# A change to a kernel

A Trainium2 kernel in raw Bass. Each change is traced through the code before it is run; then its result is given, and at the end why.

## The inputs

From the reference program:

~~~python
D_MODEL = 1024
BATCH = 1
SEQ = 256
DEPTH = 1
DEC_BATCH = 8
DEC_SEQ = 1
PAST_LEN = 2048
PAGE_SIZE = 128
D_MIX = D_MODEL
D_GMLP = D_MIX // 2
D_LRU = D_MIX - D_GMLP
GMLP_GROUPS = 4
GMLP_GROUP_DIM = D_GMLP // GMLP_GROUPS
CHUNK = 128
LRU_HEADS = 8
LRU_HEAD_DIM = D_LRU // LRU_HEADS
CONV_W = 4
LRU_C = 8.0
N_EXPERTS = 32
TOP_K = 4
D_FF_EXPERT = D_MODEL
SWIGLU_LIMIT = 7.0
SWIGLU_ALPHA = 1.702
PLE_DIM = 256
EPS = 1e-6
D_IN = 2 * D_GMLP + 2 * D_LRU
kernel_name = "hymba_gmlp_rglru_moe_decode_step"
F32 = jnp.float32
_drawn_inputs = setup_inputs
def setup_inputs(seed: int = 0) -> dict:
    key = jax.random.key(seed)
    ks = iter(jax.random.split(key, 40))
    nrm = lambda shape, s=1.0: jax.random.normal(next(ks), shape, F32) * s
    gain = lambda shape: 1.0 + nrm(shape, 0.05)
    u = jax.random.uniform(next(ks), (DEPTH, D_LRU), F32, 0.9, 0.999)
    s_root = u ** (1.0 / LRU_C)
    lam = jnp.log(s_root) - jnp.log1p(-s_root)
    return {
        "x_prompt": nrm((BATCH, SEQ, D_MODEL)),
        "x_sample": nrm((DEC_BATCH, DEC_SEQ, D_MODEL)),
        "state_conv": nrm((DEPTH, DEC_BATCH, CONV_W - 1, D_LRU)),
        "state_lru": nrm((DEPTH, DEC_BATCH, D_LRU), 0.5),
        "p_prompt": nrm((DEPTH, BATCH, SEQ, PLE_DIM)),
        "p_sample": nrm((DEPTH, DEC_BATCH, DEC_SEQ, PLE_DIM)),
        "g_mix": gain((DEPTH, D_MODEL)),
        "w_in": nrm((DEPTH, D_MODEL, D_IN), D_MODEL ** -0.5),
        "g_v": gain((DEPTH, D_GMLP)),
        "w_s": nrm((DEPTH, GMLP_GROUPS, CHUNK, CHUNK), 0.5 * CHUNK ** -0.5),
        "b_s": 1.0 + nrm((DEPTH, GMLP_GROUPS, CHUNK), 0.1),
        "conv_w": nrm((DEPTH, CONV_W, D_LRU), CONV_W ** -0.5),
        "conv_b": nrm((DEPTH, D_LRU), 0.01),
        "w_a": nrm((DEPTH, LRU_HEADS, LRU_HEAD_DIM, LRU_HEAD_DIM), LRU_HEAD_DIM ** -0.5),
        "b_a": nrm((DEPTH, LRU_HEADS, LRU_HEAD_DIM), 0.01),
        "w_x": nrm((DEPTH, LRU_HEADS, LRU_HEAD_DIM, LRU_HEAD_DIM), LRU_HEAD_DIM ** -0.5),
        "b_x": nrm((DEPTH, LRU_HEADS, LRU_HEAD_DIM), 0.01),
        "lam": lam,
        "g_oa": gain((DEPTH, D_GMLP)),
        "g_ob": gain((DEPTH, D_LRU)),
        "w_out": nrm((DEPTH, D_MIX, D_MODEL), D_MIX ** -0.5),
        "g_ffn": gain((DEPTH, D_MODEL)),
        "w_r": nrm((DEPTH, D_MODEL, N_EXPERTS), D_MODEL ** -0.5),
        "b_r": nrm((DEPTH, N_EXPERTS), 0.01),
        "w1": nrm((DEPTH, N_EXPERTS, D_MODEL, 2 * D_FF_EXPERT), D_MODEL ** -0.5),
        "b1": nrm((DEPTH, N_EXPERTS, 2 * D_FF_EXPERT), 0.01),
        "w2": nrm((DEPTH, N_EXPERTS, D_FF_EXPERT, D_MODEL), D_FF_EXPERT ** -0.5),
        "b2": nrm((DEPTH, N_EXPERTS, D_MODEL), 0.01),
        "g_ple": gain((DEPTH, D_MODEL)),
        "w_pg": nrm((DEPTH, D_MODEL, D_MODEL), D_MODEL ** -0.5),
        "b_pg": nrm((DEPTH, D_MODEL), 0.01),
        "w_pp": nrm((DEPTH, PLE_DIM, D_MODEL), PLE_DIM ** -0.5),
        "g_final": gain((D_MODEL,)),
    }
def setup_inputs(seed=0):
    import zlib
    import numpy as np
    out = dict(_drawn_inputs(seed))
    spreads = {}
    factors = {'b_a': 21.362,
     'b_x': 5.457,
     'b_r': 2.996,
     'b1': 8.0,
     'b2': 8.0,
     'g_ple': 8.0,
     'b_pg': 64.0}
    for name, (base, spread) in spreads.items():
        noise = np.random.default_rng([zlib.crc32(name.encode()), seed]).standard_normal(out[name].shape)
        drawn = base * np.exp(spread * noise) if base else spread * noise
        out[name] = __import__('jax').numpy.asarray(drawn.astype(out[name].dtype))
    for name, factor in factors.items():
        out[name] = (out[name] * factor).astype(out[name].dtype)
    return out
~~~

## The kernel

This version passes the check below. Parts that the changes do not touch are left out, as marked.

~~~python
from contextlib import ExitStack
import concourse.bass as bass
from concourse import mybir
ALU = mybir.AluOpType
ACT = mybir.ActivationFunctionType
AX = mybir.AxisListType
F32 = mybir.dt.float32
BF16 = mybir.dt.bfloat16
I32 = mybir.dt.int32
P = 128
VECTOR_ROWS = {"g_mix": (0, 8), "g_ffn": (8, 8), "g_ple": (16, 8), "conv_w": (24, 16), "conv_b": (40, 4),
               "lam": (44, 4), "b_a": (48, 4), "b_x": (52, 4), "g_oa": (56, 4), "g_ob": (60, 4)}
N_VECTOR_ROWS = 64
def decode_step(nc, a, out):
    SEQ, D = a["x_prompt"].shape[1:]
    NS = a["x_sample"].shape[0]
    DL = a["state_lru"].shape[2]
    NE, FF2 = a["w1"].shape[1], a["w1"].shape[3]
    FF = FF2 // 2
    PLE = a["w_pp"].shape[1]
    TAPS = a["conv_w"].shape[1]
    HEADS, HD = a["w_a"].shape[1], a["w_a"].shape[2]
    GROUPS = a["w_s"].shape[1]
# ... lines 24 to 27 left out
    T = SEQ + NS
    TILES = [(t, P) for t in range(SEQ // P)] + [(SEQ // P, NS)]
    NT = len(TILES)
    KD = D // P
    NB = DL // P
    HALF = 512
    assert D == 2 * HALF and FF == D and SEQ == 2 * P and GROUPS == NB and HD * 2 == P
    CAP = 64
    MAX_ROUNDS = -(-T // CAP)
    STEPS = NE * MAX_ROUNDS
    W1_SLOTS, W2_SLOTS = KD, FF // P // 2
    SLOTS = W1_SLOTS + W2_SLOTS
    MIX_ORDER, MIX_BANKS = (0, 2, 1), (0, 2, 4)
    GATE_ORDER, GATE_BANKS = (0, 2, 1), (6, 0, 2)
    TURN_BANKS = ((4, 5, 6, 7), (5, 6, 7, 0), (2, 3, 4, 5))
    PARTS = 3
    with ExitStack() as ctx:
        def sb(name, shape, dt=F32, stack=ctx):
            return stack.enter_context(nc.sbuf_tensor(name, shape, dt))
        def sem(name):
            return ctx.enter_context(nc.semaphore(name))
        bank = [ctx.enter_context(nc.psum_tensor(f"bank{i}", [P, HALF], F32)) for i in range(8)]
# ... lines 50 to 52 left out
        nT = sb("nT", [P, KD, T])
        b1_parts = sb("b1_parts", [P, FF2], BF16)
        ident = sb("ident", [P, P])
        head_sum = sb("head_sum", [P, NB, 2 * NB])
        group_sum = sb("group_sum", [P, GROUPS, GROUPS])
        ones_b = sb("ones_b", [P, P], BF16)
# ... lines 59 to 61 left out
        vecT = sb("vecT", [P, N_VECTOR_ROWS])
        pos = sb("pos", [P, NT, STEPS + 1])
        share = sb("share", [P, NT, STEPS + 1])
        eps_col = sb("eps_col", [P, 1])
        sumsq = sb("sumsq", [P, NT])
        squares = sb("squares", [P, 2])
        rms = sb("rms", [P, NT])
        rstd = sb("rstd", [P, NT])
# ... lines 70 to 72 left out
        xpad = sb("xpad", [P, NB, 3 + SEQ + 4 * NS], stack=early)
        conv = sb("conv", [P, NB, SEQ + 4 * NS], stack=early)
# ... lines 75 to 81 stand in the diff
        picked = sb("picked", [P, NT, NE], stack=mix)
        picked_b = sb("picked_b", [P, NT, NE], BF16, stack=mix)
# ... lines 84 to 86 left out
        cw = sb("cw", [P, NT, NE], stack=mix)
        lg_raw = sb("lg_raw", [P, NT, NE], stack=mix)
# ... lines 89 to 95 stand in the diff
        ug = sb("ug", [P, NB, T], stack=mix)
        rg = sb("rg", [P, NB, T], stack=mix)
# ... lines 98 to 101 left out
        vss = sb("vss", [P, NT, GROUPS], stack=mix)
        ws = sb("ws", [P, GROUPS, P], stack=mix)
        wsT = sb("wsT", [P, GROUPS, P], stack=mix)
        w00 = sb("w00", [P, GROUPS], stack=mix)
# ... lines 106 to 120 left out
        sb("under_router", [P, router_words], stack=moe)
        x_parts = sb("x_parts", [P, PARTS, 2, D], BF16, stack=moe)
        xs_parts = sb("xs_parts", [P, D], BF16, stack=moe)
        xs_mid = sb("xs_mid", [NS, D], BF16, stack=moe)
        pick = sb("pick", [P, NT, CAP], BF16, stack=moe)
        wpick = sb("wpick", [P, NT, 2 * CAP], stack=moe)
        wpickT = sb("wpickT", [P, T], stack=moe)
        b1_pick = sb("b1_pick", [P, CAP], BF16, stack=moe)
# ... lines 129 to 135 stand in the diff
        sig = sb("sig", [P, HALF], stack=moe)
        gu = sb("gu", [P, HALF], stack=moe)
# ... lines 138 to 141 left out
        gfin = sb("gfin", [P, D], stack=moe)
        moe.close()
        gate = hn
        y_out = x_parts[:].rearrange("p q t d -> p (q t d)").bitcast(F32).rearrange("p (t d) -> p t d", t=NT)
# ... lines 146 to 153 left out
        w_pp = ring[:, W1_SLOTS - 1, :].rearrange("p (k n) -> p k n", k=PLE // P)
# ... lines 155 to 167 left out
        p_in = sem("p_in")
        wpg_in = [sem(f"wpg_in{j}") for j in range(4)]
        wpp_in = sem("wpp_in")
        rows_in = sem("rows_in")
        stored = sem("stored")
# ... lines 173 to 219 left out
        ya_ready = sem("ya_ready")
# ... lines 221 to 234 left out
        moe_zeroed = sem("moe_zeroed")
# ... lines 236 to 250 left out
        y_ready = sem("y_ready")
        spread = sem("spread")
# ... lines 253 to 258 stand in the diff
        plebias_ready = sem("plebias_ready")
        plegate_ready = sem("plegate_ready")
# ... lines 261 to 263 left out
        y_final = sem("y_final")
        def vcol(name, k):
            return vecT[:, VECTOR_ROWS[name][0] + k:VECTOR_ROWS[name][0] + k + 1]
        def halves(n):
            return slice(n * HALF, (n + 1) * HALF)
        block = ctx.enter_context(nc.Block())
        @block.sync
        def _(sp):
            def load(dst, src, s, single_elements=False):
                sp.dma_start(dst, src, allow_slow_non_contiguous=single_elements).then_inc(s, 16)
# ... lines 274 to 293 left out
            sp.wait_ge(zeroed, 4)
# ... lines 295 to 306 left out
            sp.wait_ge(rows_turned, KD)
# ... lines 308 to 310 left out
            sp.wait_ge(y_ready, 1)
# ... lines 312 to 314 left out
            def load_slot(j, e):
                if j < W1_SLOTS:
                    src = a["w1"][0][bass.ds(e, 1)][:, j * P:(j + 1) * P, :].rearrange("e p n -> p (e n)")
                    sp.dma_start(ring[:, j, :], src).then_inc(slot_in[j], 16)
                else:
# ... lines 320 to 322 left out
                    sp.dma_start(ring[:, j, :].rearrange("p (q n) -> p q n", q=2), src).then_inc(slot_in[j], 16)
            for j in range(W1_SLOTS - 2):
                sp.wait_ge(z_made, NB * (j // 2 + 1))
                load_slot(j, 0)
            sp.wait_ge(vt_ready, NT)
            load(out["v_prompt"].rearrange("l b t d -> (l b t) d"), vt[:, 1, :], stored)
            load(out["v_sample"].rearrange("l b t d -> (l b t) d"), vt[0:NS, 2, :], stored)
            sp.wait_ge(news_taken, 1)
# ... lines 331 to 337 left out
            sp.wait_ge(z_made, 4 * NB)
            load(w_pp, a["w_pp"][0].rearrange("(k p) n -> p k n", p=P), wpp_in)
            load_slot(W1_SLOTS - 2, 0)
            sp.wait_ge(mixed_made, NT)
            for j in range(W1_SLOTS, SLOTS):
                load_slot(j, 0)
            sp.wait_ge(h_added, NT)
            sp.wait_ge(stored, 16 * 6)
            load(bpg[:], a["b_pg"][0].partition_broadcast(P), rows_in)
            load(gfin[:], a["g_final"].partition_broadcast(P), rows_in)
            sp.wait_ge(pw_made, NT)
            load_slot(W1_SLOTS - 1, 0)
            with sp.Fori(0, NE - 1) as e:
                for j in range(SLOTS):
                    sp.wait_ge(slots_free, e * SLOTS + j + 1)
                    load_slot(j, e + 1)
            sp.wait_ge(steps_ready, 1)
            more = sp.value_load(n_steps[0:1, 1:2], min_val=0, max_val=STEPS - NE)
            with sp.If(more > 0):
                with sp.Fori(0, more) as i:
                    for j in range(SLOTS):
                        sp.wait_ge(slots_free, (i + (NE - 1)) * SLOTS + j + 1)
                        load_slot(j, i % NE)
            for j in range(4):
                sp.wait_ge(slots_free, (more + (NE - 1)) * SLOTS + j + 1)
                load(w_pg[:, 2 * j:2 * j + 2, :],
# ... lines 364 to 374 stand in the diff
            def link(ins):
                pool_count[0] += 1
                ins.then_inc(pool_done, 1)
                pool.wait_ge(pool_done, pool_count[0])
            link(pool.memset(ident[:], 0.0))
            pool.affine_select(out=ident[:], in_=ident[:], compare_op=ALU.not_equal, fill=1.0, base=0,
# ... lines 381 to 405 left out
        def _(act):
            count = [0]
            def link(ins):
                count[0] += 1
                ins.then_inc(act_done, 1)
                act.wait_ge(act_done, count[0])
            def square_rows(t, rows, junk):
                link(act.activation(junk[0:rows, :], h[0:rows, t, :], ACT.Square, accum_out=sumsq[0:rows, t:t + 1]))
            def root_means():
                act.activation(rms[:], sumsq[:], ACT.Sqrt, bias=eps_col[:], scale=1.0 / D).then_inc(rms_ready, 1)
            def take_nT(stage, gain, banks):
                for k in range(1, KD, 2):
                    act.wait_ge(rows_turned, stage * KD + k + 1)
                    act.activation(nT[:, k, :], bank[banks[k % 4]][:, 0:T], ACT.Identity,
                                   scale=vcol(gain, k)).then_inc(nT_act, 1)
# ... lines 421 to 431 left out
            for blk in range(NB):
                z = bank[blk]
                act.wait_ge(z_made, blk + 1)
                act.activation(xpad[:, blk, 3:3 + SEQ], z[:, 0:SEQ], ACT.Copy).then_inc(z_taken, 1)
                act.activation(xpad[:, blk, 3 + SEQ:].rearrange("p (s k) -> p s k", k=4)[:, :, 3], z[:, SEQ:T],
                               ACT.Copy).then_inc(z_taken, 1)
            act.wait_ge(lam_abs_ready, 1)
            act.activation(lamt[:, 2, :], lamt[:, 1, :], ACT.Exp, scale=-1.0).then_inc(lam_exp_ready, 1)
            act.wait_ge(turned, 3)
            act.activation(wsT[:].rearrange("p g t -> p (g t)"), bank[7][:], ACT.Copy).then_inc(wsT_ready, 1)
            def take_gelu(dst, group, blocks):
                for blk in blocks:
                    act.wait_ge(z_made, group * NB + blk + 1)
                    act.activation(dst[:, blk, :], bank[blk][:, 0:T], ACT.Gelu_apprx_tanh).then_inc(z_taken, 2)
# ... lines 446 to 464 left out
            act.activation(th[:], th[:], ACT.Sqrt).then_inc(mult_ready, 1)
# ... lines 466 to 470 left out
            act.activation(vss[:], vss[:], ACT.Sqrt, bias=eps_col[:], scale=1.0 / P).then_inc(vrms_ready, 1)
            take_gelu(yb, 2, (3,))
            act.wait_ge(news_turned, 1)
            act.activation(news_rows[:], bank[7][0:36, :], ACT.Copy).then_inc(news_taken, 1)
            take_gelu(ug, 3, (0,))
            act.wait_ge(ybss_made, 1)
            act.activation(sums[:], bank[7][0:2 * NB, 0:T], ACT.Sqrt, bias=eps_col[0:2 * NB, :], scale=1.0 / HD
                           ).then_inc(ybrms_ready, 1)
            take_gelu(ug, 3, (1, 2, 3))
# ... lines 480 to 485 stand in the diff
                square_rows(t, TILES[t][1], junk1)
            take_nT(1, "g_ffn", TURN_BANKS[1])
# ... lines 488 to 490 left out
            def high_part(t, rows):
                act.wait_ge(hn_ready, NT + t + 1)
                act.activation(x_parts[0:rows, 0, t, :] if t < 2 else xs_parts[0:rows, :], hn[0:rows, t, :], ACT.Copy
                               ).then_inc(parts_h, 1)
# ... lines 495 to 504 stand in the diff
            act.wait_ge(xs_low_ready, 1)
# ... lines 506 to 514 stand in the diff
            for t in range(2):
                for m in range(2):
                    act.wait_ge(pw_made, t + 1)
                    act.activation(pw[:, t, halves(m)], bank[4 + 2 * t + m][:], ACT.Copy).then_inc(pw_ready, 1)
            for m in range(2):
                act.wait_ge(pw_made, NT)
                act.activation(pw[0:NS, 2, halves(m)], bank[1][32 * m:32 * m + NS, :], ACT.Copy).then_inc(pw_ready, 1)
            act.wait_ge(steps_ready, 1)
            n = act.value_load(n_steps[0:1, 0:1], min_val=NE, max_val=STEPS)
            with act.Fori(0, n) as i:
                act.wait_ge(gmin_ready, i + 1)
                act.activation(sig[:], gmin[:], ACT.Sigmoid, scale=ALPHA).then_inc(sig_ready, 1)
                act.wait_ge(act_turned, i + 1)
                act.activation(actT[:], bank[3][:], ACT.Copy).then_inc(actT_ready, 1)
                act.wait_ge(wpick_turned, i + 2)
# ... lines 530 to 546 stand in the diff
                                   accum_out=squares[0:rows, m:m + 1]).then_inc(squares_ready, 1)
                act.wait_ge(sumsq_ready, i + 1)
                act.activation(rms[0:rows, t:t + 1], sumsq[0:rows, t:t + 1], ACT.Sqrt, bias=eps_col[0:rows, :],
                               scale=1.0 / D).then_inc(rms_ready, 1)
        @block.vector
        def _(dve):
            count = [0]
            def link(ins):
                count[0] += 1
                ins.then_inc(dve_done, 1)
                dve.wait_ge(dve_done, count[0])
            dve.memset(eps_col[:], EPS).then_inc(zeroed, 1)
# ... lines 559 to 580 left out
            dve.tensor_copy(vecT[:], bank[0][:, 0:N_VECTOR_ROWS]).then_inc(vecT_ready, 1)
            def norm_rows():
                for t, rows in TILES:
                    dve.tensor_scalar(hn[0:rows, t, :], h[0:rows, t, :], rstd[0:rows, t:t + 1], None, ALU.mult
                                      ).then_inc(hn_ready, 1)
            def take_nT(stage, gain, banks):
                for k in range(0, KD, 2):
                    dve.wait_ge(rows_turned, stage * KD + k + 1)
                    dve.tensor_scalar(nT[:, k, :], bank[banks[k % 4]][:, 0:T], vcol(gain, k), None, ALU.mult
                                      ).then_inc(nT_dve, 1)
# ... lines 591 to 607 left out
            for blk in range(NB):
# ... lines 609 to 620 left out
                dve.scalar_tensor_tensor(out=xc[:, blk, SEQ:T], in0=sam[:, blk, :, k],
                                         scalar=vcol("conv_w", k * NB + blk),
                                         in1=conv[:, blk, SEQ:width].rearrange("p (s k) -> p s k", k=4)[:, :, k],
                                         op0=ALU.mult, op1=ALU.add).then_inc(xc_ready, 1)
# ... lines 625 to 665 left out
            for t, rows in TILES:
                dve.wait_ge(vsq_ready, t + 1)
                dve.tensor_reduce(vss[0:rows, t, :], vt[0:rows, t, :].rearrange("p (g d) -> p g d", g=GROUPS),
                                  AX.X, ALU.add).then_inc(vss_ready, 1)
# ... lines 670 to 672 left out
            dve.tensor_copy(news[:, :, 3 + 3 * NS:4 + 4 * NS], rg[:, :, SEQ - 1:T]).then_inc(news_ready, 1)
# ... lines 674 to 701 left out
            dve.reciprocal(sums[0:GROUPS, :], sums[0:GROUPS, :]).then_inc(yarstd_ready, 1)
            for g in range(GROUPS):
                dve.wait_ge(yarstd_made, g + 1)
                dve.scalar_tensor_tensor(out=ya[:, g, :], in0=ya[:, g, :], scalar=vcol("g_oa", g),
                                         in1=bank[4 + g][:, 0:T], op0=ALU.mult, op1=ALU.mult).then_inc(ya_ready, 1)
            for i, t in enumerate(MIX_ORDER):
                dve.wait_ge(mixed_made, i + 1)
                if t < 2:
                    for m in range(2):
                        ins = dve.tensor_tensor(h[:, t, halves(m)], bank[MIX_BANKS[t] + m][:], h[:, t, halves(m)],
                                                ALU.add)
                else:
                    for q in range(2):
                        for m in range(2):
                            r0 = 32 * (2 * q + m)
                            ins = dve.tensor_tensor(h[0:NS, 2, halves(m)], bank[MIX_BANKS[t]][r0:r0 + NS, :],
                                                    h[0:NS, 2, halves(m)], ALU.add)
# ... lines 719 to 728 stand in the diff
                ins = dve.scalar_tensor_tensor(out=lg[0:rows, t, 0:NE], in0=bank[1 + t][0:rows, 0:NE],
                                               scalar=rstd[0:rows, t:t + 1], in1=br_row[0:rows, :], op0=ALU.mult,
                                               op1=ALU.add)
# ... lines 732 to 734 left out
            dve.tensor_scalar(negmax[:], top[:, :, TOP_K], -1.0, None, ALU.mult).then_inc(negmax_ready, 1)
            for t in range(NT):
# ... lines 737 to 745 stand in the diff
            link(dve.reciprocal(exsum[:], exsum[:]))
            for t in range(NT):
                ins = dve.tensor_scalar(cw[:, t, :], cw[:, t, :], exsum[:, t:t + 1], None, ALU.mult)
            link(ins)
            for m in range(2):
                ins = dve.tensor_copy(wpick[:, :, CAP * m:CAP * m + NE], cw[:])
# ... lines 752 to 771 left out
            def make_b1_pick(step):
                dve.tensor_scalar(b1_pick[0:PARTS * NE, :], ones_b[0:PARTS * NE, 0:CAP],
                                  expert_pick[0:PARTS * NE, bass.ds(step, 1)], None, ALU.mult
                                  ).then_inc(b1_pick_ready, 1)
# ... lines 776 to 779 left out
            g0 = VECTOR_ROWS["g_ffn"][0]
            g_ffn_wide = vecT[:, g0:g0 + KD].unsqueeze(2).to_broadcast([P, KD, CAP])
            make_places(0)
            dve.wait_ge(consts, 3)
            make_pick(0)
            make_b1_pick(0)
# ... lines 786 to 792 stand in the diff
            link(dve.tensor_scalar(rounds[:, 1:MAX_ROUNDS], rounds[:, 1:MAX_ROUNDS], rounds[:, 0:1], None, ALU.is_lt))
            link(dve.tensor_reduce(rounds[:, 6:7], rounds[:, 1:MAX_ROUNDS], AX.X, ALU.add))
            dve.tensor_scalar(n_steps[:, 0:1], rounds[:, 6:7], float(NE), float(NE), ALU.mult, ALU.add)
            dve.tensor_scalar(n_steps[:, 1:2], rounds[:, 6:7], float(NE), None, ALU.mult).then_inc(steps_ready, 1)
            dve.wait_ge(parts_h, 6)
            dve.wait_ge(xs_low_ready, 1)
            dve.tensor_tensor(xs_parts[64:64 + NS, :], hn[0:NS, 2, :], xs_mid[:], ALU.subtract
# ... lines 800 to 803 left out
            def add_tile(t, rows, first_bank, products, added):
                dve.wait_ge(spread, products)
                dve.wait_ge(h_added, added)
                for m in range(2):
# ... lines 808 to 813 stand in the diff
                dve.wait_ge(gathered, i + 1)
                make_pick(i + 1)
                dve.wait_ge(slots_free, i * SLOTS + 1)
                for t, rows in TILES:
                    ins = dve.tensor_scalar(wpick[0:rows, t, :], slot_no[0:rows, :],
                                            pos[0:rows, t, bass.ds(i, 1)], share[0:rows, t, bass.ds(i, 1)],
                                            ALU.is_equal, ALU.mult)
                ins.then_inc(wpick_ready, 1)
                dve.wait_ge(gate_made, i + 1)
# ... lines 823 to 830 stand in the diff
                                         op1=ALU.mult).then_inc(gu_ready, 1)
# ... lines 832 to 844 stand in the diff
            dve.wait_ge(pw_ready, 2 * NT)
            for i, t in enumerate(GATE_ORDER):
                rows = TILES[t][1]
                for m in range(2):
                    dve.wait_ge(plegate_made, 2 * i + m + 1)
                    src = bank[GATE_BANKS[t] + m][:] if t < 2 else bank[GATE_BANKS[t]][32 * m:32 * m + NS, :]
                    ins = dve.scalar_tensor_tensor(out=gate[0:rows, t, halves(m)], in0=src,
                                                   scalar=rstd[0:rows, t:t + 1], in1=bpg[0:rows, halves(m)],
                                                   op0=ALU.mult, op1=ALU.add)
                    if t == 2:
                        link(ins)
                        ins = dve.scalar_tensor_tensor(out=gate[0:NS, t, halves(m)],
                                                       in0=bank[GATE_BANKS[t]][64 + 32 * m:64 + 32 * m + NS, :],
                                                       scalar=rstd[0:NS, t:t + 1], in1=gate[0:NS, t, halves(m)],
                                                       op0=ALU.mult, op1=ALU.add)
                    ins.then_inc(plebias_ready, 1)
                for m in range(2):
                    dve.wait_ge(plegate_ready, 2 * i + m + 1)
                    link(dve.tensor_tensor(gate[0:rows, t, halves(m)], gate[0:rows, t, halves(m)],
                                           pw[0:rows, t, halves(m)], ALU.mult))
                    dve.tensor_tensor(h[0:rows, t, halves(m)], gate[0:rows, t, halves(m)], h[0:rows, t, halves(m)],
                                      ALU.add).then_inc(h_final, 1)
                dve.wait_ge(squares_ready, 2 * i + 2)
                dve.tensor_tensor(sumsq[0:rows, t:t + 1], squares[0:rows, 0:1], squares[0:rows, 1:2], ALU.add
# ... lines 869 to 876 stand in the diff
                return pe.transpose(bank[banks[k % 4]][:, t * P:t * P + rows], src[0:rows, t, k * P:(k + 1) * P],
                                    ident[0:rows, 0:rows])
            def turn_chunk(src, stage, k, tiles):
                if k >= 4:
                    pe.wait_ge(nT_act if k % 2 else nT_dve, stage * (KD // 2) + (k - 4) // 2 + 1)
                for t in tiles:
                    ins = turn_tile(src, k, t, TILES[t][1], TURN_BANKS[stage])
                ins.then_inc(rows_turned, 1)
            def wait_nT(stage, k):
                pe.wait_ge(nT_act if k % 2 else nT_dve, stage * (KD // 2) + k // 2 + 1)
            pe.wait_ge(consts, 1)
            pe.wait_ge(vec_in, 16 * len(VECTOR_ROWS))
# ... lines 889 to 925 left out
            pe.wait_ge(consts, 3 + GROUPS)
# ... lines 927 to 965 left out
            for g in range(GROUPS):
# ... lines 967 to 971 left out
                for t in range(2):
                    pe.matmul(s[:, t * P:(t + 1) * P], vt[:, t, cols], wsT[:, g, :], start=False, stop=False,
                              skip_group_check=True)
                pe.matmul(s[:, SEQ:T], vt[0:NS, 2, cols], w00_diag[0:NS, g, :], start=False, stop=True,
                          skip_group_check=True).then_inc(s_made, 1)
            project(3 * NB + 3)
            def mixed(t, k, first, last):
                src = ya[:, k, :] if k < NB else yb[:, k - NB, :]
                for m in range(2):
                    ins = pe.matmul(bank[MIX_BANKS[t] + m][:], src[:, t * P:(t + 1) * P], w_out[:, k, halves(m)],
                                    start=first, stop=last)
                return ins
# ... lines 984 to 996 left out
            pe.wait_ge(yasq_ready, GROUPS)
            for g in range(GROUPS):
                ins = pe.matmul(bank[4][0:GROUPS, 0:T], group_sum[:, g, :], xc[:, g, :], start=(g == 0),
                                stop=(g == GROUPS - 1))
            ins.then_inc(yass_made, 1)
            mixed(0, NB + 2, False, False)
            mixed(0, NB + 3, False, False)
            pe.wait_ge(yarstd_ready, 1)
            for g in range(GROUPS):
# ... lines 1006 to 1014 stand in the diff
            small_tile(bank[MIX_BANKS[2]], lambda k: (ya[:, k, :] if k < NB else yb[:, k - NB, :])[:, SEQ:T], w_out,
                       KD).then_inc(mixed_made, 1)
            for g in range(GROUPS):
                ins = mixed(1, g, False, g == GROUPS - 1)
            ins.then_inc(mixed_made, 1)
            pe.wait_ge(h_added, 2)
            for k in range(4):
                for t in MIX_ORDER[:2]:
                    turn_tile(h, k, t, TILES[t][1], TURN_BANKS[1])
            pe.wait_ge(h_added, NT)
            for k in range(KD):
                turn_chunk(h, 1, k, MIX_ORDER[2:] if k < 4 else MIX_ORDER)
            pe.wait_ge(router_in, 32)
            for k in range(KD):
                wait_nT(1, k)
                for t, rows in TILES:
# ... lines 1031 to 1042 stand in the diff
                for s in range(t + 1):
                    rows_s = TILES[s][1]
                    lhs = before_b if s == t else ones_b
# ... lines 1046 to 1066 stand in the diff
                                    start=(k == 0), stop=(k == PLE // P - 1), skip_group_check=True)
            ins.then_inc(pw_made, 1)
            def gather(step, added=None):
                pe.wait_ge(pick_ready, step + 1)
                for k in range(KD):
                    cols = slice(k * P, (k + 1) * P)
                    dst = bank[3][:, k * CAP:(k + 1) * CAP]
                    for t in range(2):
                        for q in range(PARTS):
                            pe.matmul(dst, x_parts[:, q, t, cols], pick[:, t, :], start=(t == 0 and q == 0),
                                      stop=False, skip_group_check=True)
                    if k == KD - 1 and added is not None:
                        pe.wait_ge(h_added, added)
                    ins = pe.matmul(dst, xs_parts[0:32 * PARTS, cols], pick[0:32 * PARTS, 2, :], start=False,
                                    stop=True, skip_group_check=True)
                ins.then_inc(gathered, 1)
            def scatter(t, rows, first_bank):
                for m in range(2):
                    r = slice(CAP * m, CAP * (m + 1))
# ... lines 1086 to 1096 stand in the diff
            with pe.Fori(0, n) as i:
                pe.wait_ge(b1_pick_ready, i + 1)
                pe.wait_ge(wpickT_ready, i + 1)
                for part in range(2):
                    for m in range(2):
                        r = slice(CAP * m, CAP * (m + 1))
                        c = part * FF + m * HALF
                        pe.matmul(bank[part][r, :], b1_pick[0:PARTS * NE, :], b1_parts[0:PARTS * NE, c:c + HALF],
                                  start=True, stop=False, skip_group_check=True)
                pe.wait_ge(xgT_ready, i + 1)
                for k in range(W1_SLOTS):
                    pe.wait_ge(slot_in[k], (i + 1) * 16)
                    for part in range(2):
                        for m in range(2):
                            r = slice(CAP * m, CAP * (m + 1))
                            c = part * FF + m * HALF
                            ins = pe.matmul(bank[part][r, :], xgT[:, k, :], ring[:, k, c:c + HALF],
                                            start=False, stop=(k == W1_SLOTS - 1), skip_group_check=True)
# ... lines 1115 to 1117 left out
                pe.wait_ge(y_ready, i + 1)
                pe.wait_ge(h_added, i * 2 * NT + NT)
# ... lines 1120 to 1126 stand in the diff
                    ins = pe.transpose(bank[3][:, c * P:(c + 1) * P], act_sb[:, c * P:(c + 1) * P], ident[:])
                ins.then_inc(act_turned, 1)
                pe.wait_ge(wpick_ready, i + 2)
                pe.wait_ge(gmin_ready, i + 1)
                for t, rows in TILES:
                    ins = pe.transpose(bank[0][:, t * P:t * P + rows], wpick[0:rows, t, :], ident[0:rows, 0:rows])
                ins.then_inc(wpick_turned, 1)
                pe.wait_ge(actT_ready, i + 1)
                for j in range(W2_SLOTS):
                    pe.wait_ge(slot_in[W1_SLOTS + j], (i + 1) * 16)
                    for q in range(2):
                        f = 2 * j + q
                        half = (f % 4) * P + (f // 4) * CAP
                        for m in range(2):
                            c = q * D + m * HALF
                            ins = pe.matmul(bank[2][CAP * m:CAP * (m + 1), :], actT[:, half:half + CAP],
                                            ring[:, W1_SLOTS + j, c:c + HALF], start=(f == 0),
                                            stop=(f == FF // P - 1), skip_group_check=True)
                    ins.then_inc(slots_free, 1)
            pe.wait_ge(y_ready, n + 1)
            pe.wait_ge(wpickT_ready, n + 1)
# ... lines 1148 to 1165 stand in the diff
                    ins = pe.matmul(bank[GATE_BANKS[1] + m][:], nT[:, k, P:2 * P], w_pg[:, k, halves(m)],
                                    start=(k == 0), stop=(k == KD - 1))
                ins.then_inc(plegate_made, 1)
_INS = ["x_prompt", "x_sample", "state_conv", "state_lru", "p_prompt", "p_sample", "g_mix", "w_in", "g_v", "w_s",
        "b_s", "conv_w", "conv_b", "w_a", "b_a", "w_x", "b_x", "lam", "g_oa", "g_ob", "w_out", "g_ffn", "w_r",
        "b_r", "w1", "b1", "w2", "b2", "g_ple", "w_pg", "b_pg", "w_pp", "g_final"]
# ... lines 1172 to 1176 left out
    arrays, ins, outs = {}, {}, {}
# ... lines 1178 to 1180 left out
        ins[name] = nc.dram_tensor(f"in_{name}", x.shape, mybir.dt.from_np(x.dtype), kind="ExternalInput").ap()
# ... lines 1182 to 1200 left out
~~~

## The check

Each version is built for the chip and then run in the instruction-level simulator with its race detector on. The run must end, and the outputs must be finite and agree with the reference within bounds. A version can fail by a data race, a semaphore race, a deadlock, NaN or inf, wrong values, a read of memory that it has not written, or a refusal by the build. The simulator fills memory that was never written with NaN and refuses most reads of bytes that still belong to an earlier tile.

## Change 1, to the kernel above

~~~diff
--- before.py
+++ after.py
@@ -75,7 +75,7 @@
         early.close()
         mix = ExitStack()
         NL = NE + TOP_K
-        router_words = NT * (2 * NL + 5 * NE + NE // 2 + 8 + 2) + 8 + NT * PLE + 800 + 64
+        router_words = NT * (2 * NL + 5 * NE + NE // 2 + 8 + 2) + 8 + NT * PLE + PLE // P * T + 280 + 64
         lg = sb("lg", [P, NT, NL], stack=mix)
         top = sb("top", [P, NT, 8], stack=mix)
         left = sb("left", [P, NT, NL], stack=mix)
@@ -89,7 +89,8 @@
         slot1 = sb("slot1", [P, NT, NE], stack=mix)
         rounds = sb("rounds", [P, 8], stack=mix)
         p_rows = sb("p_rows", [P, NT, PLE], stack=mix)
-        sb("rest_of_early", [P, 800], stack=mix)
+        pT = sb("pT", [P, PLE // P, T], stack=mix)
+        sb("rest_of_early", [P, 280], stack=mix)
         xc = sb("xc", [P, NB, T], stack=mix)
         yb = sb("yb", [P, NB, T], stack=mix)
         ya = sb("ya", [P, NB, T], stack=mix)
@@ -129,7 +130,6 @@
         xgT = sb("xgT", [P, KD, CAP], stack=moe)
         split = ExitStack()
         rest = sb("rest", [P, 2, D], stack=split)
-        pT = sb("pT", [P, PLE // P, T], stack=split)
         split.close()
         gmin = sb("gmin", [P, HALF], stack=moe)
         uclip = sb("uclip", [P, HALF], stack=moe)
@@ -253,6 +253,9 @@
         h_added = sem("h_added")
         p_turned = sem("p_turned")
         pT_ready = sem("pT_ready")
+        tail_turned = sem("tail_turned")
+        tail_nT_dve = sem("tail_nT_dve")
+        tail_nT_act = sem("tail_nT_act")
         pw_made = sem("pw_made")
         pw_ready = sem("pw_ready")
         plegate_made = sem("plegate_made")
@@ -364,11 +367,12 @@
                      a["w_pg"][0].rearrange("(k p) n -> p k n", p=P)[:, 2 * j:2 * j + 2, :], wpg_in[j])
             for i, t in enumerate(GATE_ORDER):
                 rows = TILES[t][1]
-                sp.wait_ge(y_final, i + 1)
                 dst = (out["y_prompt"][0][t * P:(t + 1) * P, :] if t < 2
                        else out["y_sample"].rearrange("b s d -> (b s) d"))
-                load(dst, y_out[0:rows, t, :], stored)
-            sp.wait_ge(stored, 16 * 9)
+                for m in range(2):
+                    sp.wait_ge(y_final, 2 * i + m + 1)
+                    load(dst[:, halves(m)], y_out[0:rows, t, halves(m)], stored)
+            sp.wait_ge(stored, 16 * 12)
         @block.gpsimd
         def _(pool):
             pool_count = [0]
@@ -480,6 +484,9 @@
             act.wait_ge(yass_made, 1)
             act.activation(sums[0:GROUPS, :], bank[4][0:GROUPS, 0:T], ACT.Sqrt, bias=eps_col[0:GROUPS, :],
                            scale=1.0 / P).then_inc(yarms_ready, 1)
+            for k in range(PLE // P):
+                act.wait_ge(p_turned, k + 1)
+                act.activation(pT[:, k, :], bank[2 + k][:, 0:T], ACT.Copy).then_inc(pT_ready, 1)
             act.wait_ge(yarstd_made, GROUPS)
             for i, t in enumerate(MIX_ORDER[:2]):
                 act.wait_ge(h_added, i + 1)
@@ -495,10 +502,10 @@
             act.wait_ge(moe_zeroed, 1)
             high_part(0, P)
             high_part(1, P)
+            high_part(2, NS)
             act.wait_ge(negmax_ready, 1)
             for t in range(NT):
                 act.activation(ex[:, t, :], lg[:, t, 0:NE], ACT.Exp, bias=negmax[:, t:t + 1]).then_inc(ex_ready, 1)
-            high_part(2, NS)
             for t in range(2):
                 act.wait_ge(parts_r, t + 1)
                 act.activation(x_parts[:, 1, t, :], rest[:, t, :], ACT.Copy).then_inc(parts_h, 1)
@@ -506,9 +513,6 @@
             act.activation(xs_mid[:], hn[0:NS, 2, :], ACT.Copy).then_inc(parts_h, 1)
             act.wait_ge(parts_h, 6)
             act.activation(xs_parts[32:32 + NS, :], xs_mid[:], ACT.Copy).then_inc(parts_h, 1)
-            for k in range(PLE // P):
-                act.wait_ge(p_turned, k + 1)
-                act.activation(pT[:, k, :], bank[4 + k][:, 0:T], ACT.Copy).then_inc(pT_ready, 1)
             act.wait_ge(wpick_turned, 1)
             act.activation(wpickT[:], bank[0][:, 0:T], ACT.Copy).then_inc(wpickT_ready, 1)
             act.wait_ge(stored, 16 * 6)
@@ -530,17 +534,22 @@
                 act.activation(wpickT[:], bank[0][:, 0:T], ACT.Copy).then_inc(wpickT_ready, 1)
                 act.wait_ge(slots_free, (i + 1) * SLOTS)
                 act.activation(y[:], bank[2][:], ACT.Copy).then_inc(y_ready, 1)
+            for t in range(2):
+                act.wait_ge(tail_turned, 2 * t + 2)
+                for c in range(4):
+                    act.activation(nT[:, 4 + c, t * P:(t + 1) * P], bank[3 + 2 * t][:, c * P:(c + 1) * P],
+                                   ACT.Identity, scale=vcol("g_ple", 4 + c)).then_inc(tail_nT_act, 1)
             for t, rows in TILES:
                 act.wait_ge(h_added, n * (2 * NT) + NT + 2 * t + 2)
                 square_rows(t, rows, y_out[:, t, :])
             root_means()
-            take_nT(2, "g_ple", TURN_BANKS[2])
             for i, t in enumerate(GATE_ORDER):
                 rows = TILES[t][1]
                 for m in range(2):
                     act.wait_ge(plebias_ready, 2 * i + m + 1)
                     act.activation(gate[0:rows, t, halves(m)], gate[0:rows, t, halves(m)], ACT.Sigmoid
                                    ).then_inc(plegate_ready, 1)
+                link(act.activation(rms[0:1, t:t + 1], eps_col[0:1, :], ACT.Sqrt))
                 for m in range(2):
                     act.wait_ge(h_final, 2 * i + m + 1)
                     act.activation(y_out[0:rows, t, halves(m)], h[0:rows, t, halves(m)], ACT.Square,
@@ -719,10 +728,13 @@
                             if q == 0:
                                 link(ins)
                 ins.then_inc(h_added, 1)
+            dve.memset(xs_parts[:], 0.0).then_inc(moe_zeroed, 1)
+            dve.memset(wpick[:], 0.0)
             take_nT(1, "g_ffn", TURN_BANKS[1])
             dve.wait_ge(rms_ready, 2)
             link(dve.reciprocal(rstd[:], rms[:]))
             dve.wait_ge(b1_ready, 1)
+            norm_rows()
             dve.wait_ge(logits_made, 1)
             dve.wait_ge(router_in, 32)
             for t, rows in TILES:
@@ -737,9 +749,6 @@
                 link(dve.match_replace(left[:, t, :], top[:, t, :], lg[:, t, :], -3.0e38))
             link(dve.tensor_tensor(picked[:], left[:, :, 0:NE], lg[:, :, 0:NE], ALU.is_lt))
             dve.tensor_copy(picked_b[:], picked[:]).then_inc(picked_ready, 1)
-            dve.memset(xs_parts[:], 0.0).then_inc(moe_zeroed, 1)
-            norm_rows()
-            dve.memset(wpick[:], 0.0)
             dve.wait_ge(ex_ready, NT)
             link(dve.tensor_tensor(cw[:], ex[:], picked[:], ALU.mult))
             link(dve.tensor_reduce(exsum[:], cw[:], AX.X, ALU.add))
@@ -786,7 +795,7 @@
             dve.wait_ge(parts_h, 3)
             dve.tensor_tensor(hn[0:NS, 2, :], hn[0:NS, 2, :], xs_parts[0:NS, :], ALU.subtract
                               ).then_inc(xs_low_ready, 1)
-            link(dve.tensor_reduce(rounds[:, 0:1], bank[3][:, 0:NE], AX.X, ALU.max))
+            link(dve.tensor_reduce(rounds[:, 0:1], bank[2][:, 3 * NE:4 * NE], AX.X, ALU.max))
             for r in range(1, MAX_ROUNDS):
                 dve.memset(rounds[:, r:r + 1], float(CAP * r))
             link(dve.memset(rounds[:, 6:7], 0.0))
@@ -808,6 +817,28 @@
                     src = bank[first_bank + m]
                     dve.tensor_tensor(h[0:rows, t, halves(m)], src[0:rows, :], h[0:rows, t, halves(m)], ALU.add
                                       ).then_inc(h_added, 1)
+            def add_samples(first_bank, products, added):
+                dve.wait_ge(spread, products)
+                dve.wait_ge(h_added, added)
+                for m in range(2):
+                    dve.tensor_tensor(h[0:NS, 2, halves(m)], bank[first_bank][32 * m:32 * m + NS, :],
+                                      h[0:NS, 2, halves(m)], ALU.add).then_inc(h_added, 1)
+            def turned_to_nT(stage):
+                g1 = VECTOR_ROWS["g_ple"][0]
+                if stage == 0:
+                    dve.wait_ge(tail_turned, 1)
+                    dve.tensor_tensor(nT[:, 0:4, 0:P], bank[2][:].rearrange("p (k t) -> p k t", k=4),
+                                      vecT[:, g1:g1 + 4].unsqueeze(2).to_broadcast([P, 4, P]), ALU.mult
+                                      ).then_inc(tail_nT_dve, 1)
+                else:
+                    dve.wait_ge(tail_turned, 3)
+                    dve.tensor_tensor(nT[:, 0:4, P:2 * P], bank[4][:].rearrange("p (k t) -> p k t", k=4),
+                                      vecT[:, g1:g1 + 4].unsqueeze(2).to_broadcast([P, 4, P]), ALU.mult
+                                      ).then_inc(tail_nT_dve, 1)
+                    dve.wait_ge(tail_turned, 5)
+                    dve.tensor_tensor(nT[:, :, SEQ:T], bank[0][:, 0:KD * NS].rearrange("p (k t) -> p k t", k=KD),
+                                      vecT[:, g1:g1 + KD].unsqueeze(2).to_broadcast([P, KD, NS]), ALU.mult
+                                      ).then_inc(tail_nT_dve, 1)
             dve.wait_ge(steps_ready, 1)
             n = dve.value_load(n_steps[0:1, 0:1], min_val=NE, max_val=STEPS)
             with dve.Fori(0, n) as i:
@@ -823,8 +854,6 @@
                 dve.tensor_scalar(gmin[:], bank[0][:], LIMIT, None, ALU.min).then_inc(gmin_ready, 1)
                 dve.wait_ge(slots_free, i * SLOTS + W1_SLOTS)
                 dve.tensor_scalar(uclip[:], bank[1][:], LIMIT, -LIMIT, ALU.min, ALU.max).then_inc(uclip_ready, 1)
-                make_b1_pick(i + 1)
-                add_tile(0, P, 4, i * NT + 1, i * 2 * NT + NT)
                 dve.wait_ge(gmin_ready, i + 1)
                 dve.wait_ge(uclip_ready, i + 1)
                 dve.scalar_tensor_tensor(out=gu[:], in0=uclip[:], scalar=1.0, in1=gmin[:], op0=ALU.add,
@@ -832,13 +861,16 @@
                 dve.wait_ge(sig_ready, i + 1)
                 dve.wait_ge(gu_ready, i + 1)
                 dve.tensor_tensor(act_sb[:], gu[:], sig[:], ALU.mult).then_inc(act_ready, 1)
+                add_tile(0, P, 4, i * NT + 1, i * 2 * NT + NT)
+                add_tile(1, P, 6, i * NT + 2, i * 2 * NT + NT + 2)
                 make_xgT(i + 1)
-                add_tile(1, P, 6, i * NT + 2, i * 2 * NT + NT + 2)
-                add_tile(2, NS, 4, i * NT + 3, i * 2 * NT + NT + 4)
+                add_samples(4, i * NT + 3, i * 2 * NT + NT + 4)
+                make_b1_pick(i + 1)
             add_tile(0, P, 4, n * NT + 1, n * 2 * NT + NT)
+            turned_to_nT(0)
             add_tile(1, P, 6, n * NT + 2, n * 2 * NT + NT + 2)
-            add_tile(2, NS, 0, n * NT + 3, n * 2 * NT + NT + 4)
-            take_nT(2, "g_ple", TURN_BANKS[2])
+            add_samples(0, n * NT + 3, n * 2 * NT + NT + 4)
+            turned_to_nT(1)
             dve.wait_ge(rms_ready, 3)
             link(dve.reciprocal(rstd[:], rms[:]))
             dve.wait_ge(rows_in, 32)
@@ -869,8 +901,10 @@
                                   ).then_inc(sumsq_ready, 1)
                 dve.wait_ge(rms_ready, 3 + i + 1)
                 link(dve.reciprocal(rstd[0:rows, t:t + 1], rms[0:rows, t:t + 1]))
-                dve.scalar_tensor_tensor(out=y_out[0:rows, t, :], in0=h[0:rows, t, :], scalar=rstd[0:rows, t:t + 1],
-                                         in1=gfin[0:rows, :], op0=ALU.mult, op1=ALU.mult).then_inc(y_final, 1)
+                for m in range(2):
+                    dve.scalar_tensor_tensor(out=y_out[0:rows, t, halves(m)], in0=h[0:rows, t, halves(m)],
+                                             scalar=rstd[0:rows, t:t + 1], in1=gfin[0:rows, halves(m)], op0=ALU.mult,
+                                             op1=ALU.mult).then_inc(y_final, 1)
         @block.tensor
         def _(pe):
             def turn_tile(src, k, t, rows, banks):
@@ -1006,9 +1040,19 @@
                 pe.matmul(bank[4 + g][:, 0:T], ident[0:GROUPS, g:g + 1].to_broadcast([GROUPS, P]),
                           sums[0:GROUPS, :], start=True, stop=True).then_inc(yarstd_made, 1)
             pe.wait_ge(z_taken, 8 * NB)
+            pe.wait_ge(p_in, 32)
+            for k in range(PLE // P):
+                for t, rows in TILES:
+                    ins = pe.transpose(bank[2 + k][:, t * P:t * P + rows], p_rows[0:rows, t, k * P:(k + 1) * P],
+                                       ident[0:rows, 0:rows])
+                ins.then_inc(p_turned, 1)
+            for g in range(2):
+                pe.wait_ge(ya_ready, g + 1)
+                mixed(0, g, False, False)
+            pe.wait_ge(pT_ready, PLE // P)
             for blk in range(NB):
                 mixed(1, NB + blk, blk == 0, False)
-            for g in range(GROUPS):
+            for g in range(2, GROUPS):
                 pe.wait_ge(ya_ready, g + 1)
                 ins = mixed(0, g, False, g == GROUPS - 1)
             ins.then_inc(mixed_made, 1)
@@ -1031,12 +1075,14 @@
                     ins = pe.matmul(bank[1 + t][0:rows, 0:NE], nT[:, k, t * P:t * P + rows], wr[:, k, :],
                                     start=(k == 0), stop=(k == KD - 1))
             ins.then_inc(logits_made, 1)
-            pe.wait_ge(p_in, 32)
-            for k in range(PLE // P):
-                for t, rows in TILES:
-                    ins = pe.transpose(bank[4 + k][:, t * P:t * P + rows], p_rows[0:rows, t, k * P:(k + 1) * P],
-                                       ident[0:rows, 0:rows])
-                ins.then_inc(p_turned, 1)
+            pe.wait_ge(wpp_in, 16)
+            def embed(t):
+                for k in range(PLE // P):
+                    for m in range(2):
+                        ins = pe.matmul(bank[4 + 2 * t + m][:], pT[:, k, t * P:(t + 1) * P], w_pp[:, k, halves(m)],
+                                        start=(k == 0), stop=(k == PLE // P - 1))
+                ins.then_inc(pw_made, 1)
+            embed(0)
             pe.wait_ge(picked_ready, 1)
             pe.wait_ge(consts, 2)
             for t, rows in TILES:
@@ -1046,21 +1092,14 @@
                     pe.matmul(bank[2][0:rows, t * NE:(t + 1) * NE], lhs[0:rows_s, 0:rows], picked_b[0:rows_s, s, :],
                               start=(s == 0), stop=(s == t), skip_group_check=True)
             for s, rows_s in TILES:
-                ins = pe.matmul(bank[3][:, 0:NE], ones_b[0:rows_s, :], picked_b[0:rows_s, s, :], start=(s == 0),
-                                stop=(s == NT - 1))
+                ins = pe.matmul(bank[2][:, 3 * NE:4 * NE], ones_b[0:rows_s, :], picked_b[0:rows_s, s, :], start=(s == 0),
+                                stop=(s == NT - 1), skip_group_check=True)
             ins.then_inc(places_made, 1)
+            embed(1)
             pe.wait_ge(wpick_ready, 1)
             for t, rows in TILES:
                 ins = pe.transpose(bank[0][:, t * P:t * P + rows], wpick[0:rows, t, :], ident[0:rows, 0:rows])
             ins.then_inc(wpick_turned, 1)
-            pe.wait_ge(pT_ready, PLE // P)
-            pe.wait_ge(wpp_in, 16)
-            for t in range(2):
-                for k in range(PLE // P):
-                    for m in range(2):
-                        ins = pe.matmul(bank[4 + 2 * t + m][:], pT[:, k, t * P:(t + 1) * P], w_pp[:, k, halves(m)],
-                                        start=(k == 0), stop=(k == PLE // P - 1))
-                ins.then_inc(pw_made, 1)
             for k in range(PLE // P):
                 for m in range(2):
                     ins = pe.matmul(bank[1][32 * m:32 * m + NS, :], pT[:, k, SEQ:T], w_pp[:, k, halves(m)],
@@ -1086,11 +1125,17 @@
                     ins = pe.matmul(bank[first_bank + m][0:rows, :], wpickT[r, t * P:t * P + rows], y[r, :],
                                     start=True, stop=True)
                 ins.then_inc(spread, 1)
+            def scatter_samples(first_bank):
+                for m in range(2):
+                    r = slice(CAP * m, CAP * (m + 1))
+                    ins = pe.matmul(bank[first_bank][32 * m:32 * m + NS, :], wpickT[r, SEQ:T], y[r, :],
+                                    start=True, stop=True)
+                ins.then_inc(spread, 1)
             pe.wait_ge(parts_ready, 2)
             pe.wait_ge(parts_h, 7)
             pe.wait_ge(xs_low_ready, 2)
+            gather(0)
             pe.wait_ge(steps_ready, 1)
-            gather(0)
             n = pe.value_load(n_steps[0:1, 0:1], min_val=NE, max_val=STEPS)
             pe.wait_ge(pw_ready, 2 * NT)
             pe.wait_ge(b2_in, 32)
@@ -1120,7 +1165,7 @@
                 scatter(0, P, 4)
                 scatter(1, P, 6)
                 gather(i + 1, i * 2 * NT + NT + 2)
-                scatter(2, NS, 4)
+                scatter_samples(4)
                 pe.wait_ge(act_ready, i + 1)
                 pe.wait_ge(xgT_ready, i + 2)
                 for c in range(HALF // P):
@@ -1148,18 +1193,37 @@
             pe.wait_ge(h_added, n * 2 * NT + NT)
             scatter(0, P, 4)
             scatter(1, P, 6)
-            scatter(2, NS, 0)
-            pe.wait_ge(h_added, (n + 1) * 2 * NT + NT)
-            for k in range(KD):
-                turn_chunk(h, 2, k, range(NT))
+            scatter_samples(0)
+            def turn_four(t, half, dst):
+                for c in range(4):
+                    k = 4 * half + c
+                    ins = pe.transpose(dst[:, c * P:(c + 1) * P], h[:, t, k * P:(k + 1) * P], ident[:])
+                ins.then_inc(tail_turned, 1)
+            pe.wait_ge(h_added, n * 2 * NT + NT + 2)
+            turn_four(0, 0, bank[2])
+            turn_four(0, 1, bank[3])
+            pe.wait_ge(tail_nT_dve, 1)
             for k in range(KD):
                 pe.wait_ge(wpg_in[k // 2], 16)
-                wait_nT(2, k)
+                if k == 1:
+                    pe.wait_ge(h_added, n * 2 * NT + NT + 4)
+                    turn_four(1, 0, bank[4])
+                    turn_four(1, 1, bank[5])
+                elif k == 3:
+                    pe.wait_ge(h_added, (n + 1) * 2 * NT + NT)
+                    for c in range(KD):
+                        ins = pe.transpose(bank[0][:, c * NS:(c + 1) * NS], h[0:NS, 2, c * P:(c + 1) * P],
+                                           ident[0:NS, 0:NS])
+                    ins.then_inc(tail_turned, 1)
+                elif k == 4:
+                    pe.wait_ge(tail_nT_act, 4)
                 for m in range(2):
                     ins = pe.matmul(bank[GATE_BANKS[0] + m][:], nT[:, k, 0:P], w_pg[:, k, halves(m)],
                                     start=(k == 0), stop=(k == KD - 1))
                     if k == KD - 1:
                         ins.then_inc(plegate_made, 1)
+            pe.wait_ge(tail_nT_dve, 3)
+            pe.wait_ge(tail_nT_act, 2 * 4)
             small_tile(bank[GATE_BANKS[2]], lambda k: nT[:, k, SEQ:T], w_pg, KD).then_inc(plegate_made, 2)
             for m in range(2):
                 for k in range(KD):
~~~

### Trace

1. The hunks, in order.
- `pT` moves from `split` to `mix`; filler 800 becomes 280.
- New semaphores `tail_turned`, `tail_nT_dve`, `tail_nT_act`.
- SP stores half rows; `stored` ends at 16*12.
- ACT copies `pT` earlier, from banks 2,3; `high_part(2)` precedes Exp; tail copies from banks 3,5 replace `take_nT(2)`; a linked Sqrt writes `rms[0:1, t]`.
- DVE: memsets and `norm_rows` move up; `rounds` reads bank 2; new `add_samples`, `turned_to_nT`; loop reordered; `y_final` per half.
- PE: `p` transposes move into banks 2,3; `embed(0)`, `embed(1)` move up; counts go to bank 2 columns 96:128; `gather(0)` precedes `steps_ready`; new `scatter_samples`; tail transposes into banks 2,3,4,5,0.

2. Space. `pT` is 2*264 = 528 words; 528+280 = 808 against 800, and `router_words` grows by the same 8. `under_router` still covers `pT`, so `x_parts` does not overlap it.

3. Early `p` transposes into banks 2,3. They follow `z_taken` 8*NB = 32, so ACT's gelu reads of banks 0-3 are complete. `mixed(1, ...)` with `start` writes banks 2,3 after `pT_ready` 2. ACT reaches the copies after `yarms_ready`, which PE needed earlier, so there is no cycle. `pT` aliases `early` bytes; ACT's wait on `p_turned` follows `yarstd_ready` from DVE, long after the convolution reads.

4. `mixed(0, g)`: g 0,1 are `False, False`, g 3 stops. Banks 0,1 see no foreign `start`. `ins` is defined in `range(2, GROUPS)`.

5. Moved memsets. `xs_parts` and `wpick` alias `mix` buffers from `xc` on. They now follow the last `h_added` increment, after `mixed_made` 3, so PE's reads of `xc`, `ya`, `yb` are complete. ACT's third square and root lie in omitted lines. `wpick` is zeroed several links before its copy.

6. `norm_rows` follows `link(reciprocal(rstd))`. PE transposes read `h` only. `high_part(2)` waits for `hn_ready` 6, which DVE now gives before `negmax_ready`: no cycle. `parts_h` counts 1,2,3 keep their meaning.

7. `embed(0)` into banks 4,5. `TURN_BANKS[1]` is (5,6,7,0); PE passed `wait_nT(1, k)` for all k, so those reads ended. Bank 4's last read is the sample add, under `h_added` NT. `embed(1)` writes 6,7 likewise. `pw_made` order stays 1,2,3, as ACT expects.

8. Counts in bank 2, columns 96:128. The `start` at s=0 clears bits and leaves data, as the Trainium skill's page PSUM — Partial Sum Buffer states; the three earlier groups are finished and need no bits. The three count matmuls cover 128 partitions and accumulate. DVE's wait on `places_made` is in omitted lines, ahead of `make_places(0)`; the reduce follows `make_places(0)`. Next PE write of bank 2 is the W2 matmul, after `steps_ready`. `gather(0)` writes bank 3 after `pick_ready` 1, behind the logits reads, and bank 3 no longer holds counts.

9. Loop, DVE order. Trip 0: `gathered` 1, pick, wpick, gmin, uclip, gu, `act_ready`, add 0 (`spread` 1), add 1 (`spread` 2), `make_xgT(1)`, samples (`spread` 3), `make_b1_pick(1)`. PE: scatters 0,1, then `gather(1, 5)` needs `h_added` 5, given by add 0 after `act_ready`. `act_ready` needs `sig_ready`; ACT gives it after `gmin_ready` only. `scatter_samples(4)` writes bank 4 after `h_added` i*6+5, so add 0's reads are done. PE then waits `xgT_ready` i+2, given before `add_samples`. No cycle. `h_added` still gains 6 per trip: 3, 9, 15.

10. `make_b1_pick(i+1)` overwrites `b1_pick` after the `slots_free` i*12+8 wait, which follows the bias matmuls. PE trip i+1 waits `b1_pick_ready` i+2 before writing banks 0,1. Bank 0's `wpickT` copy is covered by `wpickT_ready`.

11. `scatter_samples`. m=0: rows 0:64, output partitions 0:8. m=1: rows 64:128, output partitions 32:40, same bank. These are two row tiles issued back to back into one bank. Before the change they went to banks `first_bank` and `first_bank + 1`. Quadrants differ (0 and 1), and the measured collision on the PSUM page is per bank × quadrant. The same page quotes the tiling guide that different row tiles cannot access the same bank at the same time and that software must synchronise them, with no quadrant exception. The page TensorE: Matmul & The Clock Gate says matmuls on distinct row groups run concurrently. No wait separates the two matmuls. The passing pairs into one bank, such as those in bank 1 in the `pw` tail and bank 2 in W2, share rows, so they are column tiles only. This pair is new and first executes in trip 0. It stays open as a bank conflict.

12. Tail, with H = 6n+3. `turn_four(0,0,bank[2])` follows `y_ready` n+1, so ACT's read of bank 2 is complete. Bank 3's last readers: `actT_ready` n and `xgT_ready` n+1, both awaited in the last trip. `h_added` H+2 covers tile 0.

13. Gate matmuls into banks 6,7. At k=0 PE has waited, since its tail scatters, for `tail_nT_dve` 1, `wpg_in[0]` and `h_added` H+2 only. Banks 6,7 hold `scatter(1, P, 6)`. DVE's order is `add_tile(0)`, `turned_to_nT(0)` (increments `tail_nT_dve` to 1), then `add_tile(1, P, 6, ...)`, which reads banks 6 and 7 and lifts `h_added` to H+4. Is the k=0 matmul `bank[GATE_BANKS[0] + m]`, with GATE_BANKS[0] = 6 and `start=(k == 0)`, ordered after that read? The wait `h_added, n * 2 * NT + NT + 4` stands under `if k == 1`, after the k=0 matmuls. The removed `h_added, (n + 1) * 2 * NT + NT` wait was the cover. `wpg_in[0]` comes from SP, which waits only on `slots_free`. Nothing orders the write against the read: the same increment releases PE while DVE begins `add_tile(1)`. This is an unordered write over unread data on every schedule.

14. Remaining tail. Banks 4,5 are turned after H+4; bank 0 after H+6, which covers `add_samples(0)`. `tail_turned` runs 1..5 as awaited. `small_tile` into bank 0 waits for `tail_nT_dve` 3. Tile 1's gate into banks 2,3 follows both nT waits. ACT waits `tail_turned` 4, which needs only DVE progress: no cycle.

15. The linked Sqrt writes `rms[0, t]` after `plebias_ready`, which follows DVE's linked reciprocal of `rms`. The link orders it before the real Sqrt. `stored`: 6 + 6 = 12 DMAs, matching 16*12.

16. Weighing. Step 13 is certain: banks 6,7 are overwritten by PE with no wait on `add_tile(1)`'s reads. Step 11 is possible and would come earlier, and it is also a bank conflict. No deadlock or build refusal was found in the printed lines. The forecast is a data race.

Verdict before the run: it fails with a data race (chance of passing: 3 in 100).

### Result

The version failed with a data race.

~~~text
PsumBankConflict: PSUM bank conflict (core 0): PE WRITE(bank6) and the earlier DVE READ(bank6) both use PSUM bank 6, partitions 0-31, and nothing orders them: the earlier instruction is DVE instruction #834 and engine PE is only synchronized with DVE instructions through #833.
Prior Instruction I-1226 : DVE TensorTensor wait:S[h_added]>=R[DVE_tmp_1223] out=[dt.float32@h_set+1024:[[3072, 128], [1, 512]]] in=[dt.float32@bank6_set:[[512, 128], [1, 512]], dt.float32@h_set+1024:[[3072, 128], [1, 512]]] op=AluOpType.add  update:S[h_added]++1
Current Instruction I-2132 :  PE Matmult wait:S[wpg_in0]>=16 out=[dt.float32@bank6_set:[[512, 128], [1, 512]]] in=[dt.float32@ring_set:[[24576, 128], [1, 512]], dt.float32@nT_set:[[2112, 128], [1, 128]]] start_tensor_calc=True stop_tensor_calc=False tile_size=(128, 128) tile_position=(0, 0) 
~~~

## Trying a fix

Step 13 found this fault. I-2132 is its k=0 gate matmul into bank 6, released by `wpg_in0`; DVE #834 (I-1226) is `add_tile(1)`'s first read, with PE synchronized only through #833. The repair puts the H+4 wait before both k=0 writes, covering bank 7 too.

~~~diff
--- before.py
+++ after.py
@@ -1204,8 +1204,8 @@
             turn_four(0, 1, bank[3])
             pe.wait_ge(tail_nT_dve, 1)
+            pe.wait_ge(h_added, n * 2 * NT + NT + 4)
             for k in range(KD):
                 pe.wait_ge(wpg_in[k // 2], 16)
                 if k == 1:
-                    pe.wait_ge(h_added, n * 2 * NT + NT + 4)
                     turn_four(1, 0, bank[4])
                     turn_four(1, 1, bank[5])
~~~

Both reads by `add_tile(1)` now precede the first write of banks 6 and 7. Its own wait, `spread` n*NT+2, is met by scatters PE has already issued, so no cycle arises; no count or space changes. The tile 1 turns at k=1 remain covered. The loop's `scatter_samples` was not reported before PE reached the tail. A fault later in the tail, or wrong values, could still show. Chance of passing: 86 in 100.

The patched version passed the check.

The pass confirms that the `+ 4` wait placed before the loop orders the k=0 matmuls behind `add_tile(1)`; the patched version was not run on a chip. The patch cures the fault and keeps the staged tail. It gives up only the overlap of the k=0 gate matmuls with that add. Another place to mend is a bank tuple in which `GATE_BANKS[0]` avoids unread banks and the banks that the tail turns write during its gate matmuls, and the other tiles' gate banks stay apart from it. The passing run does not prove each hunk alone.

## Why change 1 failed

The rule comes from the Trainium skill's page PSUM — Partial Sum Buffer: two engines on one bank and quadrant need a semaphore between them. The original kernel had that order from `pe.wait_ge(h_added, (n + 1) * 2 * NT + NT)`, ahead of all the gate matmuls. By that page a chip is harmed too: an overlap raises `PSUM_COLLISION` with wrong reads, and an earlier write overwrites the unread scatter.

The trace in hindsight. Step 13 decided it, with the pair that the message names. Its last sentence is too strong in one point: the order is missing on every schedule, but where `wpg_in[0]` arrives late the read may already be done, so the data is not unread on every schedule.

Step 14 is false three times. "`small_tile` into bank 0": `GATE_BANKS[2]` is 2. "Tile 1's gate into banks 2,3": `GATE_BANKS[1]` is 0, so banks 0 and 1. The waits `tail_nT_dve` 3 and `tail_nT_act` 8 precede both. "needs only DVE progress": before the turns that raise `tail_turned` to 4, PE also waits for `wpg_in[0]`, a load that SP issues. SP waits there for `slots_free` counts that PE has already given, so there is still no cycle.

Step 11's open point, two row tiles of `scatter_samples` in one bank, stays in the patched version; the simulator accepts it in quadrants 0 and 1, which settles nothing about the chip (not run).

Steps 2, 3, 5, 8 and 9 rested on left-out lines: the `mix` allocations, parts of the convolution and of the gelu copies, ACT's third square, DVE's wait on `places_made`, `make_places` and `make_xgT`.

To carry over. When a change replaces one wide wait with staged waits, list for each write to a PSUM bank and quadrant the earlier accesses that other engines make to it, and check that a wait already passed at that write covers them, from the first trip of a loop on. Index the bank tuples with the actual tile number.
